# A change to a kernel

A Trainium2 kernel in Tile. Each change is traced through the code before it is run; then its result is given, and at the end why.

## The inputs

From the reference program:

~~~python
D_MODEL = 1024
BATCH = 1
SEQ = 1024
DEPTH = 1
N_META = 16
CHUNK = 128
META_PAD = (-N_META) % CHUNK
RET_HEADS = 8
RET_DK = 64
RET_DV = 128
RET_QK_W = RET_HEADS * RET_DK
RET_V_W = RET_HEADS * RET_DV
MLA_HEADS = 8
MLA_Q_RANK = 384
MLA_KV_RANK = 256
MLA_NOPE = 64
MLA_ROPE = 32
MLA_DV = 64
MLA_QK = MLA_NOPE + MLA_ROPE
D_FF = ((-(-8 * D_MODEL // 3) + 255) // 256) * 256
ROPE_BASE = 10000.0
RMS_EPS = 1e-6
GN_EPS = 1e-5
SPLIT_SIZES = (RET_QK_W, RET_QK_W, RET_V_W, RET_V_W, MLA_Q_RANK, MLA_KV_RANK, MLA_ROPE, D_MODEL, D_MODEL)
SPLIT_IDX = tuple(int(s) for s in np.cumsum(SPLIT_SIZES)[:-1])
D_IN = int(sum(SPLIT_SIZES))
kernel_name = "hybrid_retention_mla_gated_encoder"
_drawn_inputs = setup_inputs
def setup_inputs(seed: int = 0) -> dict:
    key = jax.random.key(seed)
    ks = jax.random.split(key, 24)
    f32 = jnp.float32
    def nrm(k, shape, fan_in):
        return jax.random.normal(k, shape, f32) * (fan_in ** -0.5)
    def gain(k, shape):
        return 1.0 + 0.02 * jax.random.normal(k, shape, f32)
    h_idx = jnp.arange(RET_HEADS, dtype=f32)
    gamma = 1.0 - 2.0 ** (-5.0 - h_idx)
    decay_base = jnp.log(-jnp.log(gamma))
    return {
        'x': jax.random.normal(ks[0], (BATCH, SEQ, D_MODEL), f32),
        'meta_tokens': jax.random.normal(ks[1], (N_META, D_MODEL), f32),
        'norm_mix_w': gain(ks[2], (DEPTH, D_MODEL)),
        'w_in': nrm(ks[3], (DEPTH, D_MODEL, D_IN), D_MODEL),
        'ret_decay_fwd': decay_base[None] + 0.05 * jax.random.normal(ks[4], (DEPTH, RET_HEADS), f32),
        'ret_decay_bwd': decay_base[None] + 0.05 * jax.random.normal(ks[5], (DEPTH, RET_HEADS), f32),
        'ret_gn_w': gain(ks[6], (DEPTH, RET_V_W)),
        'w_ret_out': nrm(ks[7], (DEPTH, RET_V_W, D_MODEL), RET_V_W),
        'mla_q_norm_w': gain(ks[8], (DEPTH, MLA_Q_RANK)),
        'w_uq': nrm(ks[9], (DEPTH, MLA_Q_RANK, MLA_HEADS * MLA_QK), MLA_Q_RANK),
        'mla_kv_norm_w': gain(ks[10], (DEPTH, MLA_KV_RANK)),
        'w_uk': nrm(ks[11], (DEPTH, MLA_KV_RANK, MLA_HEADS * MLA_NOPE), MLA_KV_RANK),
        'w_uv': nrm(ks[12], (DEPTH, MLA_KV_RANK, MLA_HEADS * MLA_DV), MLA_KV_RANK),
        'w_mla_out': nrm(ks[13], (DEPTH, MLA_HEADS * MLA_DV, D_MODEL), MLA_HEADS * MLA_DV),
        'w_o': nrm(ks[14], (DEPTH, D_MODEL, D_MODEL), D_MODEL),
        'norm_ffn_w': gain(ks[15], (DEPTH, D_MODEL)),
        'w_ffn_gate': nrm(ks[16], (DEPTH, D_MODEL, D_FF), D_MODEL),
        'w_ffn_up': nrm(ks[17], (DEPTH, D_MODEL, D_FF), D_MODEL),
        'w_ffn_down': nrm(ks[18], (DEPTH, D_FF, D_MODEL), D_FF),
        'norm_final_w': gain(ks[19], (D_MODEL,)),
    }
def setup_inputs(seed=0):
    import zlib
    import numpy as np
    out = dict(_drawn_inputs(seed))
    spreads = {}
    factors = {'norm_mix_w': 3.718,
     'ret_gn_w': 7.971,
     'mla_q_norm_w': 8.0,
     'mla_kv_norm_w': 8.0,
     'norm_ffn_w': 12.805,
     'norm_final_w': 8.057}
    for name, (base, spread) in spreads.items():
        noise = np.random.default_rng([zlib.crc32(name.encode()), seed]).standard_normal(out[name].shape)
        drawn = base * np.exp(spread * noise) if base else spread * noise
        out[name] = __import__('jax').numpy.asarray(drawn.astype(out[name].dtype))
    for name, factor in factors.items():
        out[name] = (out[name] * factor).astype(out[name].dtype)
    return out
~~~

## The kernel

This version passes the check below.

~~~python
from contextlib import ExitStack
import numpy as np
import concourse.bass as bass
import concourse.tile as tile
from concourse import mybir
from concourse.masks import make_identity
F32 = mybir.dt.float32
F32R = mybir.dt.float32r
AF = mybir.ActivationFunctionType
ALU = mybir.AluOpType
AX = mybir.AxisListType
PSUM = bass.MemoryType.PSUM
DRAM = bass.MemoryType.DRAM
P = 128
D = 1024
S = 1024
NM = 16
L = S + NM
H = 8
DFF = 2816
NF = DFF // P
KT = D // P
NB = S // P
EPS = 1e-6
GN_EPS = 1e-5
RCH = ((0, 512), (512, 512))
ACH = ((0, 348), (348, 346), (694, 346))
FG = ((0, 6), (6, 6), (12, 5), (17, 5))
C_MIX, C_FFN, C_FIN, C_GN, C_QN, C_KVN = 0, 8, 16, 24, 32, 35
NCOL = 37
def build(nc, tc, A, out, stop=None, dbg=None):
    top = ExitStack()
    pe, act, dve, pool = nc.tensor, nc.scalar, nc.vector, nc.gpsimd
    count = [0]
    def mk(pl, shape, tag, dt=F32):
        count[0] += 1
        return pl.tile(list(shape), dt, tag=tag, name=f"{tag}_{count[0]}")
    def sb(ctx, name, bufs=1, side=None, space=None):
        kw = {"reuse_waits": "tile"}
        if side:
            kw["side"] = side
        if space is not None:
            kw["space"] = space
            if space == DRAM:
                kw = {"space": space}
        return ctx.enter_context(tc.tile_pool(name=name, bufs=bufs, **kw))
    load = nc.sync.dma_start
    store = nc.sync.dma_start
    def f(t):
        return t.bitcast(F32)
    cp = sb(top, "const")
    dram = sb(top, "scratch", space=DRAM)
    ident = mk(cp, (P, P), "ident")
    make_identity(nc, ident)
    ones = mk(cp, (P, 1), "ones")
    pool.memset(ones, 1.0)
    eps_c = mk(cp, (P, 1), "eps")
    pool.memset(eps_c, EPS)
    gneps_c = mk(cp, (P, 1), "gneps")
    pool.memset(gneps_c, GN_EPS)
    cols = mk(cp, (P, NCOL), "cols")
    load(cols, A["cols"])
    rstd = mk(cp, (P, NB + 1), "rstd")
    rst2 = mk(cp, (P, NB + 1), "rst2")
    z_d = mk(dram, (H, P, S), "z_d")
    r_d = mk(dram, (KT, P, S), "r_d")
    s_d = mk(dram, (KT, P, S), "s_d")
    o_d = mk(dram, (4, P, S), "o_d")
    l_d = mk(dram, (H, NB, P), "l_d")
    def column(c):
        return cols[:, c : c + 1]
    def weights(pl, src, n, tag="w"):
        raw = mk(pl, (P, n), tag + "r")
        load(raw, src)
        hi = mk(pl, (P, n), tag + "h", F32R)
        lo = mk(pl, (P, n), tag + "l", F32R)
        act.copy(hi, raw)
        dve.tensor_sub(lo, raw, f(hi))
        return hi, lo
    def mm3(ps, sh, sl, mh, ml, start, stop):
        pe.matmul(ps, sh, mh, start=start, stop=False)
        pe.matmul(ps, sh, ml, start=False, stop=False)
        pe.matmul(ps, sl, mh, start=False, stop=stop)
    def gemm(ps, w, xs, kt, lo, n):
        wh, wl = w
        for k in range(kt):
            ks = slice(k * P, (k + 1) * P)
            xh, xl = xs[k]
            mm3(ps, wh[:, ks], wl[:, ks], xh[:, lo : lo + n], xl[:, lo : lo + n], k == 0, k == kt - 1)
    def token_sums(ps, sq, lo, blocks):
        for b in blocks:
            n = P if b < NB else NM
            pe.matmul(ps[:n, b : b + 1], sq[:, b * P - lo : b * P - lo + n], ones, start=True, stop=True)
    def both(fn, blocks):
        fn(P, slice(blocks[0], min(blocks[-1] + 1, NB)))
        if blocks[-1] == NB:
            fn(NM, slice(NB, NB + 1))
    def spread(pspool, tag, dst, col, blocks, lo=0, engine=None):
        for g in range(0, len(blocks), 4):
            bl = blocks[g : g + 4]
            ps = mk(pspool, (P, 512), tag)
            w = 0
            for b in bl:
                n = P if b < NB else NM
                pe.matmul(ps[:, w : w + n], col[:n, b : b + 1].broadcast_to([n, P]), ident[:n, :n], start=True, stop=True)
                w += n
            s0 = bl[0] * P - lo
            act.copy(dst[:, s0 : s0 + w], ps[:, :w])
    right = ExitStack()
    with ExitStack() as c1:
        wp = sb(c1, "w1", 3)
        up = sb(c1, "u")
        rbp = sb(c1, "rb")
        pm = sb(c1, "ps_mm", 4, space=PSUM)
        pc = sb(c1, "ps_core", 1, space=PSUM)
        uh = [mk(up, (P, L), f"uh{k}", F32R) for k in range(KT)]
        ul = [mk(up, (P, L), f"ul{k}", F32R) for k in range(KT)]
        u = list(zip(uh, ul))
        rstd_b = mk(rbp, (P, L), "rstd_b")
        with ExitStack() as c2:
            tb = sb(c2, "tables")
            dec = mk(tb, (P, 2 * H), "dec")
            dmat = [mk(tb, (P, P), f"dmat{h}") for h in range(H)]
            tf = [mk(tb, (P, P), f"tf{p}") for p in range(4)]
            tbk = [mk(tb, (P, P), f"tbk{p}") for p in range(4)]
            kwf = mk(tb, (P, H), "kwf")
            kwb = mk(tb, (P, H), "kwb")
            kwm = mk(tb, (P, H), "kwm")
            gch = mk(tb, (P, H), "gch")
            cosf = mk(tb, (P, L), "cosf")
            sinf = mk(tb, (P, L), "sinf")
            c3 = ExitStack()
            cw = sb(c3, "start", 1)
            cw2 = sb(c3, "start2", 2)
            idx = mk(cw, (P, 4 * P + 3), "idx")
            def rv_weights(p):
                return [weights(wp, A["w_rv"][p, :, i * 1024 : (i + 1) * 1024], 1024) for i in range(2)]
            def rv_block(ps, w, b, ks, n):
                for k in ks:
                    wh, wl = w[k // 4]
                    c = slice((k % 4) * 256, (k % 4) * 256 + 256)
                    t = slice(b * P, b * P + n)
                    mm3(ps[:n, :256], uh[k][:, t], ul[k][:, t], wh[:, c], wl[:, c], k == 0, k == KT - 1)
            def rv_out(v, ps, b, n):
                act.mul(v[:n, b, :], ps[:n, :256], rstd[:n, b : b + 1])
            ssa = mk(cw, (P, L), "ssa")
            ssb = mk(cw, (P, L), "ssb")
            w_rv0 = None
            early = [mk(pm, (P, 512), "mm") for _ in range(4)]
            for k in range(KT):
                xk = mk(cw2, (P, L), "xk")
                load(xk, A["xT"][k])
                if k == 0:
                    w_rv0 = rv_weights(0)
                act.mul(uh[k], xk, column(C_MIX + k))
                dve.scalar_tensor_tensor(ul[k], xk, column(C_MIX + k), f(uh[k]), ALU.mult, ALU.subtract)
                acc = ssa if k % 2 == 0 else ssb
                if k < 2:
                    act.square(acc, xk)
                else:
                    sq = mk(cw2, (P, L), "sq")
                    act.square(sq, xk)
                    pool.tensor_add(acc, acc, sq)
                for b in range(4):
                    rv_block(early[b], w_rv0, b, [k], P)
            pool.tensor_add(ssa, ssa, ssb)
            ps = mk(pc, (P, 512), "tr")
            token_sums(ps, ssa, 0, range(NB + 1))
            def fin(n, bs):
                act.activation(rst2[:n, bs], ps[:n, bs], AF.Sqrt, bias=eps_c[:n], scale=1.0 / D)
                dve.reciprocal(rstd[:n, bs], rst2[:n, bs])
                dve.tensor_mul(rst2[:n, bs], rstd[:n, bs], rstd[:n, bs])
            both(fin, range(NB + 1))
            spread(pc, "u", rstd_b, rstd, list(range(NB + 1)))
            load(idx, A["idx"])
            load(dec, A["dec"].broadcast_to([P, 2 * H]))
            load(cosf, A["cR"])
            load(sinf, A["sR"])
            dve.tensor_mul(cosf, cosf, rstd_b)
            dve.tensor_mul(sinf, sinf, rstd_b)
            act.activation(dec, dec, AF.Exp)
            dve.tensor_scalar(dec, dec, -1.0, None, ALU.mult)
            ip, im = idx[:, 0:P], idx[:, P : 2 * P]
            rowf, rowb = idx[:, 2 * P : 3 * P], idx[:, 3 * P : 4 * P]
            for h in range(H):
                lf, lb = dec[:, h : h + 1], dec[:, H + h : H + h + 1]
                t = mk(cw2, (P, P), "dt")
                dve.tensor_scalar(t, ip, lf, None, ALU.mult)
                dve.scalar_tensor_tensor(t, im, lb, t, ALU.mult, ALU.add)
                act.activation(t, t, AF.Exp)
                dve.tensor_scalar(dmat[h], t, 0.125, None, ALU.mult)
                act.activation(kwf[:, h : h + 1], idx[:, 4 * P : 4 * P + 1], AF.Exp, scale=lf)
                act.activation(kwb[:, h : h + 1], idx[:, 4 * P + 1 : 4 * P + 2], AF.Exp, scale=lb)
                act.activation(kwm[:NM, h : h + 1], idx[:NM, 4 * P + 2 : 4 * P + 3], AF.Exp, scale=lf[:NM])
                hs = slice((h % 2) * 64, (h % 2) * 64 + 64)
                act.activation(tf[h // 2][hs], rowf[hs], AF.Exp, scale=lf[hs])
                act.activation(tbk[h // 2][hs], rowb[hs], AF.Exp, scale=lb[hs])
            act.activation(gch[0:64], dec[0:64, 0:H], AF.Exp, scale=float(P))
            act.activation(gch[64:128], dec[64:128, H : 2 * H], AF.Exp, scale=float(P))
            dve.tensor_scalar(kwf, kwf, 0.125, None, ALU.mult)
            dve.tensor_scalar(kwb, kwb, 0.125, None, ALU.mult)
            dve.tensor_scalar(kwm[:NM], kwm[:NM], 0.125, None, ALU.mult)
            c3.close()
            cw = sb(c2, "core", 1)
            cw2 = sb(c2, "core2", 2)
            def project_v(p):
                v = mk(cw2, (P, NB + 1, 256), "v")
                w = w_rv0 if p == 0 else rv_weights(p)
                for b in range(NB + 1):
                    n = P if b < NB else NM
                    if p == 0 and b < 4:
                        t = early[b]
                    else:
                        t = mk(pm, (P, 512), "mm")
                        rv_block(t, w, b, range(KT), n)
                    rv_out(v, t, b, n)
                return v
            def project_rope(m, dst, chunks):
                w = weights(wp, A["w_in"][m], D)
                for lo, n in chunks:
                    ps = mk(pm, (P, 512), "mm")
                    gemm(ps[:, :n], w, u, KT, lo, n)
                    sw = mk(cw2, (P, 512), "sw")
                    for a, b in ((0, 32), (32, 0), (64, 96), (96, 64)):
                        act.copy(sw[a : a + 32, :n], ps[b : b + 32, :n])
                    c = slice(lo, lo + n)
                    dve.tensor_mul(dst[:, c], ps[:, :n], cosf[:, c])
                    dve.tensor_mul(sw[:, :n], sw[:, :n], sinf[:, c])
                    pool.tensor_add(dst[:, c], dst[:, c], sw[:, :n])
            def project_gate(m, dst):
                w = weights(wp, A["w_in"][m], D)
                for lo, n in RCH:
                    ps = mk(pm, (P, 512), "mm")
                    gemm(ps, w, u, KT, lo, n)
                    t = mk(cw2, (P, 512), "sw")
                    dve.tensor_mul(t, ps, rstd_b[:, lo : lo + n])
                    act.activation(dst[:, lo : lo + n], t, AF.Silu)
            def core(p, v, rq, rk, sil):
                kw = mk(cw, (P, NB, 2, P), "kw")
                km = mk(cw, (P, 2, 64), "km")
                for g in range(2):
                    ps = mk(pc, (P, 4, P), "tr")
                    for c in range(4):
                        pe.transpose(ps[:, c, :], rk[:, (4 * g + c) * P : (4 * g + c + 1) * P], ident)
                    for h in range(2):
                        hh = 2 * p + h
                        src = ps[:, :, h * 64 : h * 64 + 64]
                        act.mul(kw[:, 4 * g : 4 * g + 4, h, 0:64], src, kwf[:, hh : hh + 1])
                        dve.tensor_scalar(kw[:, 4 * g : 4 * g + 4, h, 64:128], src, kwb[:, hh : hh + 1], None, ALU.mult)
                ps = mk(pc, (P, 4, P), "tr")
                pe.transpose(ps[:NM, 0, :], rk[:, S:L], ident)
                for h in range(2):
                    hh = 2 * p + h
                    act.mul(km[:NM, h, :], ps[:NM, 0, h * 64 : h * 64 + 64], kwm[:NM, hh : hh + 1])
                for h in range(2):
                    hh = 2 * p + h
                    hs = slice(h * 64, h * 64 + 64)
                    vs = slice(h * P, (h + 1) * P)
                    qw = mk(cw2, (P, NB, P), "qw")
                    rq3 = rq[hs].rearrange("p (c i) -> p c i", i=P)
                    pool.tensor_mul(qw[0:64], rq3, tf[p][hs].unsqueeze(1).broadcast_to([64, NB, P]))
                    pool.tensor_mul(qw[64:128], rq3, tbk[p][hs].unsqueeze(1).broadcast_to([64, NB, P]))
                    st = mk(cw2, (P, NB, P), "st")
                    um = mk(pc, (P, 4, P), "tr")
                    pe.matmul(um[:64, 0, :], km[:NM, h, :], v[:NM, NB, vs], start=True, stop=True)
                    act.copy(st[0:64, 0, :], um[:64, 0, :])
                    pool.memset(st[64:128, NB - 1, :], 0.0)
                    ups = [mk(pc, (P, 4, P), f"u{'' if g == 0 else 1}") for g in range(2)]
                    for c in range(NB):
                        pe.matmul(ups[c // 4][:, c % 4, :], kw[:, c, h, :], v[:, c, vs], start=True, stop=True)
                    g64f, g64b = gch[0:64, hh : hh + 1], gch[64:128, hh : hh + 1]
                    for c in range(NB - 1):
                        dve.scalar_tensor_tensor(
                            st[0:64, c + 1, :], st[0:64, c, :], g64f, ups[c // 4][0:64, c % 4, :], ALU.mult, ALU.add)
                        b = NB - 1 - c
                        dve.scalar_tensor_tensor(
                            st[64:128, b - 1, :], st[64:128, b, :], g64b, ups[b // 4][64:128, b % 4, :], ALU.mult, ALU.add)
                    for g in range(2):
                        sc = mk(pc, (P, 4, P), "tr")
                        for c in range(4):
                            t = slice((4 * g + c) * P, (4 * g + c + 1) * P)
                            pe.matmul(sc[:, c, :], rk[hs, t], rq[hs, t], start=True, stop=True)
                        a = mk(cw2, (P, 4, P), "a")
                        dve.tensor_mul(a, sc, dmat[hh].unsqueeze(1).broadcast_to([P, 4, P]))
                        y = mk(pc, (P, 4, P), "y")
                        for c in range(4):
                            b = 4 * g + c
                            pe.matmul(y[:, c, :], a[:, c, :], v[:, b, vs], start=True, stop=False)
                            pe.matmul(y[:, c, :], qw[:, b, :], st[:, b, :], start=False, stop=True)
                        bn = mk(cw2, (P, 4, 6), "bn")
                        mv = mk(cw2, (P, 4, 2), "mv")
                        sd = mk(cw2, (P, 4), "sd")
                        for c in range(4):
                            dve.bn_stats(bn[:, c, :], y[:, c, :])
                            dve.bn_aggr(mv[:, c, :], bn[:, c, :])
                        act.activation(sd, mv[:, :, 1], AF.Sqrt, bias=gneps_c)
                        dve.reciprocal(sd, sd)
                        yn = mk(cw2, (P, 4, P), "yn")
                        for c in range(4):
                            dve.tensor_scalar(yn[:, c, :], y[:, c, :], mv[:, c, 0:1], sd[:, c : c + 1], ALU.subtract, ALU.mult)
                        yt = mk(pc, (P, 4, P), "tr")
                        for c in range(4):
                            pe.transpose(yt[:, c, :], yn[:, c, :], ident)
                        zt = mk(cw2, (P, 4 * P), "zt")
                        dve.scalar_tensor_tensor(
                            zt, yt.rearrange("p c i -> p (c i)"), column(C_GN + hh), sil[h][:, g * 512 : g * 512 + 512],
                            ALU.mult, ALU.mult)
                        store(z_d[hh, :, g * 512 : g * 512 + 512], zt)
            for p in range(4):
                v = project_v(p)
                rq = mk(cw2, (P, S), "rq")
                rk = mk(cw2, (P, L), "rk")
                project_rope(p, rq, RCH)
                project_rope(4 + p, rk, ACH)
                sil = []
                for h in range(2):
                    t = mk(cw, (P, S), f"sil{h}")
                    project_gate(8 + 2 * p + h, t)
                    sil.append(t)
                core(p, v, rq, rk, sil)
        with ExitStack() as c2:
            gp = sb(c2, "gates", 2)
            zp = sb(c2, "z")
            z = []
            for k in range(KT):
                raw = mk(gp, (P, S), "zraw")
                load(raw, z_d[k])
                zh = mk(zp, (P, S), f"zh{k}", F32R)
                zl = mk(zp, (P, S), f"zl{k}", F32R)
                act.copy(zh, raw)
                pool.tensor_sub(zl, raw, f(zh))
                z.append((zh, zl))
            def gate(m, lo, n):
                ps = mk(pm, (P, 512), "mm")
                gemm(ps, m, u, KT, lo, n)
                t = mk(gp, (P, 512), "gt")
                dve.tensor_mul(t, ps, rstd_b[:, lo : lo + n])
                g = mk(gp, (P, 512), "g", F32)
                act.activation(g, t, AF.Sigmoid)
                return g
            for m in range(KT):
                w = weights(wp, A["w_in"][24 + m], D)
                for lo, n in RCH:
                    store(s_d[m, :, lo : lo + n], gate(w, lo, n))
            for m in range(KT):
                w = weights(wp, A["w_in"][16 + m], D)
                wo = weights(wp, A["w_ro"][m], D)
                for lo, n in RCH:
                    g = gate(w, lo, n)
                    ps = mk(pm, (P, 512), "mm")
                    gemm(ps, wo, z, KT, lo, n)
                    dve.tensor_mul(g, ps, g)
                    store(r_d[m, :, lo : lo + n], g)
        ap = sb(right, "latent", 1, side="right")
        cq = [(mk(ap, (P, S), f"cqh{k}", F32R), mk(ap, (P, S), f"cql{k}", F32R)) for k in range(3)]
        ckv = [(mk(ap, (P, L), f"ckh{k}", F32R), mk(ap, (P, L), f"ckl{k}", F32R)) for k in range(2)]
        krh, krl = mk(ap, (48, L), "krh", F32R), mk(ap, (48, L), "krl", F32R)
        vt = mk(ap, (P, NB + 1, H, P), "vt", F32R)
        sq_c = mk(ap, (P, NB + 1), "sq_c")
        skv_c = mk(ap, (P, NB + 1), "skv_c")
        with ExitStack() as c2:
            lp = sb(c2, "lat", 1)
            def latent(m0, nk, dst, chunks, cw0, width, col, post, blocks):
                ss = mk(lp, (P, width), "ss")
                for k in range(nk):
                    w = weights(wp, A["w_in"][m0 + k], D)
                    for lo, n in chunks:
                        c = slice(lo, lo + n)
                        ps = mk(pm, (P, 512), "mm")
                        gemm(ps[:, :n], w, u, KT, lo, n)
                        hi, low = dst[k]
                        act.mul(hi[:, c], ps[:, :n], column(cw0 + k))
                        dve.scalar_tensor_tensor(low[:, c], ps[:, :n], column(cw0 + k), f(hi)[:, c], ALU.mult, ALU.subtract)
                        if k == 0:
                            act.square(ss[:, c], ps[:, :n])
                        else:
                            t = mk(lp, (P, 512), "lsq")
                            act.square(t[:, :n], ps[:, :n])
                            pool.tensor_add(ss[:, c], ss[:, c], t[:, :n])
                ps = mk(pc, (P, 512), "tr")
                token_sums(ps, ss, 0, blocks)
                def fin(n, bs):
                    dve.scalar_tensor_tensor(col[:n, bs], ps[:n, bs], 1.0 / (nk * P), rst2[:n, bs], ALU.mult, ALU.mult)
                    act.activation(col[:n, bs], col[:n, bs], AF.Sqrt, bias=eps_c[:n])
                    dve.reciprocal(col[:n, bs], col[:n, bs])
                    dve.scalar_tensor_tensor(col[:n, bs], col[:n, bs], post, rstd[:n, bs], ALU.mult, ALU.mult)
                both(fin, blocks)
            latent(35, 2, ckv, ACH, C_KVN, L, skv_c, 1.0, range(NB + 1))
            wkr = weights(wp, A["w_kr"], KT * 48)
            for lo, n in ACH:
                c = slice(lo, lo + n)
                ps = mk(pm, (P, 512), "mm")
                for k in range(KT):
                    ks = slice(k * 48, (k + 1) * 48)
                    mm3(ps[:48, :n], wkr[0][:, ks], wkr[1][:, ks], uh[k][:, c], ul[k][:, c], k == 0, k == KT - 1)
                cm, sm = mk(lp, (NM, 348), "cm"), mk(lp, (NM, 348), "sm")
                load(cm[:, :n], A["cM"][:NM, c])
                load(sm[:, :n], A["sM"][:NM, c])
                kr = mk(lp, (48, 348), "kr")
                pool.memset(kr, 0.0)
                k1, k2 = mk(lp, (NM, 348), "k1"), mk(lp, (NM, 348), "k2")
                dve.tensor_mul(k1[:, :n], ps[0:16, :n], rstd_b[0:16, c])
                dve.tensor_mul(k2[:, :n], ps[32:48, :n], rstd_b[32:48, c])
                ta, tb_ = mk(lp, (NM, 348), "ta"), mk(lp, (NM, 348), "tb")
                dve.tensor_mul(ta[:, :n], k1[:, :n], cm[:, :n])
                dve.tensor_mul(tb_[:, :n], k2[:, :n], sm[:, :n])
                dve.tensor_sub(kr[0:16, :n], ta[:, :n], tb_[:, :n])
                ta, tb_ = mk(lp, (NM, 348), "ta"), mk(lp, (NM, 348), "tb")
                dve.tensor_mul(ta[:, :n], k1[:, :n], sm[:, :n])
                dve.tensor_mul(tb_[:, :n], k2[:, :n], cm[:, :n])
                dve.tensor_add(kr[32:48, :n], ta[:, :n], tb_[:, :n])
                act.copy(krh[:, c], kr[:, :n])
                dve.tensor_sub(krl[:, c], kr[:, :n], f(krh)[:, c])
            latent(32, 3, cq, RCH, C_QN, S, sq_c, 96.0**-0.5, range(NB))
            wuv = weights(wp, A["w_uv"], D)
            for b in range(NB + 1):
                n = P if b < NB else NM
                t = slice(b * P, b * P + n)
                ps = mk(pm, (P, 512), "mm")
                for k in range(2):
                    ks = slice(k * 512, (k + 1) * 512)
                    mm3(ps[:n], ckv[k][0][:, t], ckv[k][1][:, t], wuv[0][:, ks], wuv[1][:, ks], k == 0, k == 1)
                ps3 = ps[:n].rearrange("p (h d) -> p h d", d=64)
                act.mul(vt[:n, b, :, 0:64], ps3, skv_c[:n, b : b + 1])
                dve.scalar_tensor_tensor(
                    vt[:n, b, :, 64:128], ps3, skv_c[:n, b : b + 1], f(vt)[:n, b, :, 0:64], ALU.mult, ALU.subtract)
    with ExitStack() as c1:
        qk = sb(c1, "qk", 2)
        wa = sb(c1, "wa", 2)
        ps_s = sb(c1, "ps_s", 4, space=PSUM)
        ps_t = sb(c1, "ps_t", 2, space=PSUM)
        ps_o = sb(c1, "ps_o", 1, space=PSUM)
        ps_m = sb(c1, "ps_m", 1, space=PSUM)
        qr_d = [[mk(dram, (P, S), f"qr{i}{j}") for j in range(2)] for i in range(2)]
        with ExitStack() as c2:
            rp = sb(c2, "rope", 1)
            rp2 = sb(c2, "rope2", 2)
            wx = [weights(wa, A["w_uq"][4 + i], 384, "q") for i in range(2)]
            for lo, n in RCH:
                c = slice(lo, lo + n)
                cm, sm = mk(rp, (P, 512), "qcm"), mk(rp, (P, 512), "qsm")
                load(cm, A["cM"][:, c])
                load(sm, A["sM"][:, c])
                xx = []
                for i in range(2):
                    ps = mk(ps_m, (P, 512), "m")
                    gemm(ps, wx[i], cq, 3, lo, n)
                    t = mk(rp, (P, 512), f"x{i}")
                    act.copy(t, ps)
                    xx.append(t)
                for i in range(2):
                    ta, tb_ = mk(rp, (P, 512), "ra"), mk(rp, (P, 512), "rb_")
                    dve.tensor_mul(ta, xx[i], cm)
                    pool.tensor_mul(tb_, xx[1 - i], sm)
                    (dve.tensor_add if i else dve.tensor_sub)(ta, ta, tb_)
                    hi, lw = mk(rp2, (P, 512), "rh", F32R), mk(rp2, (P, 512), "rl", F32R)
                    act.copy(hi, ta)
                    dve.tensor_sub(lw, ta, f(hi))
                    store(qr_d[i][0][:, c], f(hi))
                    store(qr_d[i][1][:, c], f(lw))
        w1 = sb(c1, "att1", 1)
        w2 = sb(c1, "att2", 2)
        ptp = sb(c1, "pt", 2)
        skv_b = mk(w1, (P, L), "skv_b")
        spread(ps_t, "t", skv_b, skv_c, list(range(NB + 1)))
        def heads(p):
            wq = weights(wa, A["w_uq"][p], 384, "q")
            wk = weights(wa, A["w_uk"][p], 256, "k")
            qs, ks = [], []
            for h in range(2):
                hh = 2 * p + h
                q = [mk(qk, (96, S), f"q{j}", F32R) for j in range(2)]
                k = [mk(qk, (96, L), f"k{j}", F32R) for j in range(2)]
                for j, kj in enumerate((krh, krl)):
                    load(f(k[j])[64:80], f(kj)[0:16])
                    load(f(k[j])[80:96], f(kj)[32:48])
                    for i in range(2):
                        load(f(q[j])[64 + 16 * i : 80 + 16 * i], qr_d[i][j][hh * 16 : hh * 16 + 16])
                qs.append(q)
                ks.append(k)
            for lo, n in ACH:
                c = slice(lo, lo + n)
                ps = mk(ps_m, (P, 512), "m")
                gemm(ps[:, :n], wk, ckv, 2, lo, n)
                for h in range(2):
                    hs = slice(64 * h, 64 * h + 64)
                    kf = mk(w2, (64, 348), "kf")
                    dve.tensor_mul(kf[:, :n], ps[hs, :n], skv_b[hs, c])
                    act.copy(ks[h][0][0:64, c], kf[:, :n])
                    pool.tensor_sub(ks[h][1][0:64, c], kf[:, :n], f(ks[h][0])[0:64, c])
            for lo, n in RCH:
                c = slice(lo, lo + n)
                ps = mk(ps_m, (P, 512), "m")
                gemm(ps, wq, cq, 3, lo, n)
                for h in range(2):
                    hs = slice(64 * h, 64 * h + 64)
                    act.copy(qs[h][0][0:64, c], ps[hs])
                    dve.tensor_sub(qs[h][1][0:64, c], ps[hs], f(qs[h][0])[0:64, c])
            return qs, ks
        def attend(hh, q, k):
            ou = mk(w2, (64, S), "ou")
            sums = mk(w2, (P, NB, 3), "sums")
            for qc in range(4):
                pth = mk(ptp, (P, NB + 1, 256), "pth", F32R)
                ptl = mk(ptp, (P, NB + 1, 256), "ptl", F32R)
                tm = None
                prs = []
                for s in range(2):
                    qb = 2 * qc + s
                    t = slice(qb * P, (qb + 1) * P)
                    mx = mk(w2, (P, 3), "mx")
                    nm = mk(w2, (P, 2), "nm")
                    pr = mk(w2, (P, L), "pr")
                    sps = []
                    for j, (lo, n) in enumerate(ACH):
                        ps = mk(ps_s, (P, 512), "s")
                        c = slice(lo, lo + n)
                        mm3(ps[:, :n], q[0][:, t], q[1][:, t], k[0][:, c], k[1][:, c], True, True)
                        dve.reduce_max(mx[:, j : j + 1], ps[:, :n], axis=AX.X)
                        sps.append(ps)
                    dve.tensor_reduce(nm[:, 0:1], mx, axis=AX.X, op=ALU.max, negate=True)
                    dve.tensor_mul(nm[:, 1:2], nm[:, 0:1], sq_c[:, qb : qb + 1])
                    for j, (lo, n) in enumerate(ACH):
                        act.activation(pr[:, lo : lo + n], sps[j][:, :n], AF.Exp, bias=nm[:, 1:2],
                                       scale=sq_c[:, qb : qb + 1], accum_out=sums[:, qb, j : j + 1])
                    prs.append(pr)
                    for g in range(2):
                        tp = mk(ps_t, (P, 4, P), "t")
                        for i in range(4):
                            b = 4 * g + i
                            pe.transpose(tp[:, i, :], pr[:, b * P : (b + 1) * P], ident)
                        d = (slice(None), slice(4 * g, 4 * g + 4), slice(s * P, (s + 1) * P))
                        act.copy(pth[d], tp)
                        dve.tensor_sub(ptl[d], tp, f(pth)[d])
                tm = mk(ps_t, (P, 4, P), "t")
                for s in range(2):
                    pe.transpose(tm[:NM, s, :], prs[s][:, S:L], ident)
                tmf = tm[:NM, 0:2, :].rearrange("p s i -> p (s i)")
                act.copy(pth[:NM, NB, :], tmf)
                dve.tensor_sub(ptl[:NM, NB, :], tmf, f(pth)[:NM, NB, :])
                po = mk(ps_o, (P, 512), "o")
                for b in range(NB + 1):
                    n = P if b < NB else NM
                    for x, j in ((pth, 0), (ptl, 1)):
                        pe.matmul(po[:, :256], vt[:n, b, hh, :], x[:n, b, :], start=(b == 0 and j == 0), stop=(b == NB and j == 1))
                tmp = mk(w2, (64, 256), "ot")
                act.copy(tmp, po[64:128, :256])
                dve.tensor_add(ou[:, qc * 256 : qc * 256 + 256], po[0:64, :256], tmp)
            sm = mk(w2, (P, NB), "sm")
            dve.tensor_reduce(sm, sums, axis=AX.X, op=ALU.add)
            dve.reciprocal(sm, sm)
            tp = mk(ps_t, (P, 4, P), "t")
            pe.transpose(tp[:NB, 0, :], sm, ident)
            rr = mk(w2, (NB, P), "rr")
            act.copy(rr, tp[:NB, 0, :])
            store(l_d[hh], rr)
            lb = mk(w1, (64, S), "lb")
            load(lb, l_d[hh].rearrange("b i -> (b i)").unsqueeze(0).broadcast_to([64, S]))
            pool.tensor_mul(ou, ou, lb)
            store(o_d[hh // 2, (hh % 2) * 64 : (hh % 2) * 64 + 64, :], ou)
        for p in range(4):
            qs, ks = heads(p)
            for h in range(2):
                attend(2 * p + h, qs[h], ks[h])
    right.close()
    with ExitStack() as c1:
        wp = sb(c1, "w3", 3)
        hp = sb(c1, "h2")
        h2 = [[mk(hp, (P, 512), f"h2{m}{c}") for c in range(2)] for m in range(KT)]
        pm = sb(c1, "ps_mm3", 6, space=PSUM)
        pr_ = sb(c1, "ps_r3", 2, space=PSUM)
        r2c = mk(hp, (P, NB + 1), "r2c")
        rs2_b = mk(hp, (P, S), "rs2_b")
        slot = sb(c1, "slot", 56)
        t3 = sb(c1, "t3", 2)
        ssum = [mk(hp, (P, 512), f"ssum{c}") for c in range(2)]
        def slots():
            return mk(slot, (P, 512), "slot", F32R), mk(slot, (P, 512), "slot", F32R)
        def gemm_s(ps, w, xs, kt, c):
            wh, wl = w
            for k in range(kt):
                ks = slice(k * P, (k + 1) * P)
                xh, xl = xs[k][c]
                mm3(ps, wh[:, ks], wl[:, ks], xh, xl, k == 0, k == kt - 1)
        o = []
        for k in range(4):
            oc = []
            for c in range(2):
                raw = mk(t3, (P, 512), "ta3")
                load(raw, o_d[k, :, c * 512 : c * 512 + 512])
                oh, ol = slots()
                act.copy(oh, raw)
                dve.tensor_sub(ol, raw, f(oh))
                oc.append((oh, ol))
            o.append(oc)
        mg = []
        for m in range(KT):
            w = weights(wp, A["w_mo"][m], 512)
            mc = []
            for c in range(2):
                cs = slice(c * 512, c * 512 + 512)
                sg, r = mk(t3, (P, 512), "tb3"), mk(t3, (P, 512), "tc3")
                load(sg, s_d[m, :, cs])
                load(r, r_d[m, :, cs])
                ps = mk(pm, (P, 512), "mm")
                gemm_s(ps, w, o, 4, c)
                dve.tensor_mul(sg, ps, sg)
                pool.tensor_add(r, r, sg)
                gh, gl = slots()
                act.copy(gh, r)
                dve.tensor_sub(gl, r, f(gh))
                mc.append((gh, gl))
            mg.append(mc)
        def norm_cols(ss_c, c, dst):
            ps = mk(pr_, (P, 512), "r3")
            bl = range(4 * c, 4 * c + 4)
            token_sums(ps, ss_c, c * 512, bl)
            bs = slice(4 * c, 4 * c + 4)
            act.activation(r2c[:, bs], ps[:, bs], AF.Sqrt, bias=eps_c, scale=1.0 / D)
            dve.reciprocal(r2c[:, bs], r2c[:, bs])
            spread(pr_, "r3", dst, r2c, list(bl))
        u2 = [[None, None] for _ in range(KT)]
        for c in range(2):
            for m in range(KT):
                w = weights(wp, A["w_o"][m], D)
                xk = mk(t3, (P, 512), "ta3")
                load(xk, A["xT"][m, :, c * 512 : c * 512 + 512])
                ps = mk(pm, (P, 512), "mm")
                gemm_s(ps, w, mg, KT, c)
                dve.tensor_add(h2[m][c], ps, xk)
                hi, lw = slots()
                act.mul(hi, h2[m][c], column(C_FFN + m))
                dve.scalar_tensor_tensor(lw, h2[m][c], column(C_FFN + m), f(hi), ALU.mult, ALU.subtract)
                u2[m][c] = (hi, lw)
                if m == 0:
                    act.square(ssum[c], h2[m][c])
                else:
                    t = mk(t3, (P, 512), "tc3")
                    act.square(t, h2[m][c])
                    pool.tensor_add(ssum[c], ssum[c], t)
            norm_cols(ssum[c], c, rs2_b)
        for gi, (g0, gn) in enumerate(FG):
            hid = []
            for j in range(g0, g0 + gn):
                wg = weights(wp, A["w_g"][j], D)
                wu = weights(wp, A["w_u"][j], D)
                hc = []
                for c in range(2):
                    cs = slice(c * 512, c * 512 + 512)
                    pg = mk(pm, (P, 512), "mm")
                    gemm_s(pg, wg, u2, KT, c)
                    pu = mk(pm, (P, 512), "mm")
                    gemm_s(pu, wu, u2, KT, c)
                    tg, tu = mk(t3, (P, 512), "ta3"), mk(t3, (P, 512), "tb3")
                    dve.tensor_mul(tg, pg, rs2_b[:, cs])
                    act.activation(tg, tg, AF.Silu)
                    dve.tensor_mul(tu, pu, rs2_b[:, cs])
                    pool.tensor_mul(tu, tu, tg)
                    hh, hl = slots()
                    act.copy(hh, tu)
                    dve.tensor_sub(hl, tu, f(hh))
                    hc.append((hh, hl))
                hid.append(hc)
            last = gi == len(FG) - 1
            order = [(m, c) for c in range(2) for m in range(KT)] if last else [(m, c) for m in range(KT) for c in range(2)]
            w, wm = None, None
            for m, c in order:
                if w is None or wm != m:
                    w, wm = weights(wp, A["w_d"][m, :, g0 * P : (g0 + gn) * P], gn * P), m
                ps = mk(pm, (P, 512), "mm")
                gemm_s(ps, w, hid, gn, c)
                dve.tensor_add(h2[m][c], ps, h2[m][c])
                if last:
                    if m == 0:
                        act.square(ssum[c], h2[m][c])
                    else:
                        t = mk(t3, (P, 512), "tc3")
                        act.square(t, h2[m][c])
                        pool.tensor_add(ssum[c], ssum[c], t)
                    if m == KT - 1:
                        norm_cols(ssum[c], c, rs2_b)
                        for i in range(KT):
                            cs = slice(c * 512, c * 512 + 512)
                            dve.scalar_tensor_tensor(h2[i][c], h2[i][c], column(C_FIN + i), rs2_b[:, cs], ALU.mult, ALU.mult)
                            store(out[i, :, cs], h2[i][c])
    top.close()
def _tiles(w):
    k, m = w.shape
    return w.reshape(k // P, P, m // P, P).transpose(2, 1, 0, 3).reshape(m // P, P, k)
def host_arrays(inp):
    g = {n: np.asarray(a) for n, a in inp.items()}
    x = g["x"][0]
    w_in = g["w_in"][0]
    cut = np.cumsum([512, 512, 1024, 1024, 384, 256, 32, 1024, 1024])[:-1]
    rq, rk, rv, rg, wcq, wckv, wkr, wg1, wg2 = np.split(w_in, cut, axis=1)
    a = {}
    a["xT"] = np.concatenate([x, g["meta_tokens"]], axis=0).T.reshape(KT, P, L)
    a["w_in"] = np.concatenate([_tiles(t) for t in (rq, rk, rg, wg1, wg2, wcq, wckv)], axis=0)
    a["w_rv"] = rv.reshape(KT, P, 4, 256).transpose(2, 1, 0, 3).reshape(4, P, KT * 256)
    pad = np.zeros((D, 16), np.float32)
    a["w_kr"] = np.concatenate([wkr[:, :16], pad, wkr[:, 16:]], axis=1).reshape(KT, P, 48).transpose(1, 0, 2).reshape(P, KT * 48)
    a["w_ro"] = _tiles(g["w_ret_out"][0])
    a["w_mo"] = _tiles(g["w_mla_out"][0])
    a["w_o"] = _tiles(g["w_o"][0])
    uq = g["w_uq"][0].reshape(384, H, 96)
    a["w_uq"] = _tiles(np.concatenate(
        [uq[:, :, :64].reshape(384, 512), uq[:, :, 64:80].reshape(384, P), uq[:, :, 80:].reshape(384, P)], axis=1))
    a["w_uk"] = _tiles(g["w_uk"][0])
    a["w_uv"] = g["w_uv"][0].reshape(2, P, 512).transpose(1, 0, 2).reshape(P, 1024)
    a["w_g"] = _tiles(g["w_ffn_gate"][0])
    a["w_u"] = _tiles(g["w_ffn_up"][0])
    a["w_d"] = _tiles(g["w_ffn_down"][0])
    vec = [g[n].reshape(-1) for n in ("norm_mix_w", "norm_ffn_w", "norm_final_w", "ret_gn_w", "mla_q_norm_w", "mla_kv_norm_w")]
    a["cols"] = np.concatenate(vec).reshape(NCOL, P).T
    a["dec"] = np.concatenate([g["ret_decay_fwd"].reshape(-1), g["ret_decay_bwd"].reshape(-1)]).reshape(1, 2 * H)
    pos = np.concatenate([np.arange(NM, L), np.arange(NM)]).astype(np.float32)
    def rot(half):
        inv = np.float32(10000.0) ** (-np.arange(half, dtype=np.float32) / np.float32(half))
        ang = inv.astype(np.float32)[:, None] * pos[None, :]
        return np.cos(ang).astype(np.float32), np.sin(ang).astype(np.float32)
    c, s = rot(32)
    a["cR"] = np.concatenate([c, c, c, c], axis=0)
    a["sR"] = np.concatenate([-s, s, -s, s], axis=0)
    c, s = rot(16)
    a["cM"] = np.tile(c, (H, 1))
    a["sM"] = np.tile(s, (H, 1))
    i = np.arange(P, dtype=np.float32)
    rel = i[None, :] - i[:, None]
    one = np.ones((P, 1), np.float32)
    a["idx"] = np.concatenate(
        [np.maximum(rel, 0), np.maximum(-rel, 0), one * (i + 1)[None], one * (P - i)[None],
         (P - 1 - i)[:, None], i[:, None], (NM - 1 - i)[:, None]], axis=1).astype(np.float32)
    return {n: np.ascontiguousarray(t, dtype=np.float32) for n, t in a.items()}
def kernel(**inputs):
    import concourse.bacc as bacc
    from concourse.bass_utils import run_bass_kernel_spmd
    arrays = host_arrays(inputs)
    nc = bacc.Bacc("TRN2", target_bir_lowering=False, num_devices=1)
    aps = {n: nc.dram_tensor("in_" + n, a.shape, mybir.dt.from_np(a.dtype), kind="ExternalInput").ap() for n, a in arrays.items()}
    out = nc.dram_tensor("out_y", (KT, P, S), F32, kind="ExternalOutput").ap()
    with tile.TileContext(nc) as tc:
        build(nc, tc, aps, out)
    r = run_bass_kernel_spmd(nc, [{"in_" + n: a for n, a in arrays.items()}], core_ids=[0])
    y = np.asarray(r.results[0]["out_y"])
    return np.ascontiguousarray(y.reshape(D, S).T).reshape(1, S, D)
~~~

## The check

Each version is built for the chip and then run in the instruction-level simulator with its race detector on. The run must end, and the outputs must be finite and agree with the reference within bounds. A version can fail by a data race, a semaphore race, a deadlock, NaN or inf, wrong values, a read of memory that it has not written, or a refusal by the build. The simulator fills memory that was never written with NaN and refuses most reads of bytes that still belong to an earlier tile. Tile gives a tile its slot at its first write; tiles of one tag take their slots in the order in which the code first writes them, while other ready work may be reordered; a deadlock over slots is found when the kernel is built. The race detector takes semaphore waits and drains, with what follows from them, as order. Queue order serves between TensorE's matmuls and transposes, except in the row-tile case below; on another engine it does not order a compute instruction's write after an earlier compute instruction's read, whatever the distance. It also counts as data races, when nothing orders them, two engines on one PSUM bank and 32-partition quadrant, reads included; two matmuls from different row tiles of one tiling mode into one bank and quadrant; and two Pool instructions in which different Q7 cores both read or both write the same 16 partitions, the cores being counted from each operand's start partition. A wait on an engine's compute instruction covers its earlier compute instructions. Most reads of SBUF or PSUM bytes last written under another tensor's name are refused, padding included.

## Change 1, to the kernel above

~~~diff
--- before.py
+++ after.py
@@ -133,8 +133,8 @@
             cw = sb(c3, "start", 1)
             cw2 = sb(c3, "start2", 2)
             idx = mk(cw, (P, 4 * P + 3), "idx")
-            def rv_weights(p):
-                return [weights(wp, A["w_rv"][p, :, i * 1024 : (i + 1) * 1024], 1024) for i in range(2)]
+            def rv_weights(p, i):
+                return weights(wp, A["w_rv"][p, :, i * 1024 : (i + 1) * 1024], 1024)
             def rv_block(ps, w, b, ks, n):
                 for k in ks:
                     wh, wl = w[k // 4]
@@ -143,35 +143,37 @@
                     mm3(ps[:n, :256], uh[k][:, t], ul[k][:, t], wh[:, c], wl[:, c], k == 0, k == KT - 1)
             def rv_out(v, ps, b, n):
                 act.mul(v[:n, b, :], ps[:n, :256], rstd[:n, b : b + 1])
-            ssa = mk(cw, (P, L), "ssa")
-            ssb = mk(cw, (P, L), "ssb")
-            w_rv0 = None
-            early = [mk(pm, (P, 512), "mm") for _ in range(4)]
+            w_rv0 = []
+            early = [mk(pc, (P, 2, 256), t) for t in ("tr", "u", "u1", "y")]
+            ps = mk(pm, (P, 512), "mm")
             for k in range(KT):
                 xk = mk(cw2, (P, L), "xk")
                 load(xk, A["xT"][k])
-                if k == 0:
-                    w_rv0 = rv_weights(0)
+                if k % 4 == 0:
+                    w_rv0.append(rv_weights(0, k // 4))
                 act.mul(uh[k], xk, column(C_MIX + k))
                 dve.scalar_tensor_tensor(ul[k], xk, column(C_MIX + k), f(uh[k]), ALU.mult, ALU.subtract)
-                acc = ssa if k % 2 == 0 else ssb
-                if k < 2:
-                    act.square(acc, xk)
-                else:
-                    sq = mk(cw2, (P, L), "sq")
-                    act.square(sq, xk)
-                    pool.tensor_add(acc, acc, sq)
-                for b in range(4):
-                    rv_block(early[b], w_rv0, b, [k], P)
-            pool.tensor_add(ssa, ssa, ssb)
-            ps = mk(pc, (P, 512), "tr")
-            token_sums(ps, ssa, 0, range(NB + 1))
+                sq = mk(cw2, (P, L), "sq")
+                act.square(sq, xk)
+                wh, wl = w_rv0[k // 4]
+                c = slice((k % 4) * 256, (k % 4) * 256 + 256)
+                for b in range(NB):
+                    t = slice(b * P, b * P + P)
+                    e = early[b // 2][:, b % 2, :]
+                    s = k == 0 and b % 2 == 0
+                    pe.matmul(e, uh[k][:, t], wh[:, c], start=s, stop=False, skip_group_check=True)
+                    pe.matmul(e, uh[k][:, t], wl[:, c], start=False, stop=False, skip_group_check=True)
+                    pe.matmul(e, ul[k][:, t], wh[:, c], start=False, stop=k == KT - 1, skip_group_check=True)
+                for b in range(NB + 1):
+                    n = P if b < NB else NM
+                    pe.matmul(ps[:n, b : b + 1], sq[:, b * P : b * P + n], ones, start=k == 0 and b == 0,
+                              stop=k == KT - 1, skip_group_check=True)
             def fin(n, bs):
                 act.activation(rst2[:n, bs], ps[:n, bs], AF.Sqrt, bias=eps_c[:n], scale=1.0 / D)
                 dve.reciprocal(rstd[:n, bs], rst2[:n, bs])
                 dve.tensor_mul(rst2[:n, bs], rstd[:n, bs], rstd[:n, bs])
             both(fin, range(NB + 1))
-            spread(pc, "u", rstd_b, rstd, list(range(NB + 1)))
+            spread(pm, "mm", rstd_b, rstd, list(range(NB + 1)))
             load(idx, A["idx"])
             load(dec, A["dec"].broadcast_to([P, 2 * H]))
             load(cosf, A["cR"])
@@ -205,11 +207,11 @@
             cw2 = sb(c2, "core2", 2)
             def project_v(p):
                 v = mk(cw2, (P, NB + 1, 256), "v")
-                w = w_rv0 if p == 0 else rv_weights(p)
+                w = w_rv0 if p == 0 else [rv_weights(p, i) for i in range(2)]
                 for b in range(NB + 1):
                     n = P if b < NB else NM
-                    if p == 0 and b < 4:
-                        t = early[b]
+                    if p == 0 and b < NB:
+                        t = early[b // 2][:, b % 2, :]
                     else:
                         t = mk(pm, (P, 512), "mm")
                         rv_block(t, w, b, range(KT), n)
@@ -352,9 +354,10 @@
                     dve.tensor_mul(g, ps, g)
                     store(r_d[m, :, lo : lo + n], g)
         ap = sb(right, "latent", 1, side="right")
+        wa = sb(right, "wa", 1, side="right")
         cq = [(mk(ap, (P, S), f"cqh{k}", F32R), mk(ap, (P, S), f"cql{k}", F32R)) for k in range(3)]
         ckv = [(mk(ap, (P, L), f"ckh{k}", F32R), mk(ap, (P, L), f"ckl{k}", F32R)) for k in range(2)]
-        krh, krl = mk(ap, (48, L), "krh", F32R), mk(ap, (48, L), "krl", F32R)
+        kr_d = [mk(dram, (48, L), f"kr{j}") for j in range(2)]
         vt = mk(ap, (P, NB + 1, H, P), "vt", F32R)
         sq_c = mk(ap, (P, NB + 1), "sq_c")
         skv_c = mk(ap, (P, NB + 1), "skv_c")
@@ -409,8 +412,11 @@
                 dve.tensor_mul(ta[:, :n], k1[:, :n], sm[:, :n])
                 dve.tensor_mul(tb_[:, :n], k2[:, :n], cm[:, :n])
                 dve.tensor_add(kr[32:48, :n], ta[:, :n], tb_[:, :n])
-                act.copy(krh[:, c], kr[:, :n])
-                dve.tensor_sub(krl[:, c], kr[:, :n], f(krh)[:, c])
+                krh, krl = mk(lp, (48, 348), "krh", F32R), mk(lp, (48, 348), "krl", F32R)
+                act.copy(krh, kr)
+                dve.tensor_sub(krl, kr, f(krh))
+                store(kr_d[0][:, c], f(krh)[:, :n])
+                store(kr_d[1][:, c], f(krl)[:, :n])
             latent(32, 3, cq, RCH, C_QN, S, sq_c, 96.0**-0.5, range(NB))
             wuv = weights(wp, A["w_uv"], D)
             for b in range(NB + 1):
@@ -425,9 +431,8 @@
                 dve.scalar_tensor_tensor(
                     vt[:n, b, :, 64:128], ps3, skv_c[:n, b : b + 1], f(vt)[:n, b, :, 0:64], ALU.mult, ALU.subtract)
     with ExitStack() as c1:
-        qk = sb(c1, "qk", 2)
-        wa = sb(c1, "wa", 2)
-        ps_s = sb(c1, "ps_s", 4, space=PSUM)
+        qk = sb(c1, "qk", 3)
+        ps_s = sb(c1, "ps_s", 2, space=PSUM)
         ps_t = sb(c1, "ps_t", 2, space=PSUM)
         ps_o = sb(c1, "ps_o", 1, space=PSUM)
         ps_m = sb(c1, "ps_m", 1, space=PSUM)
@@ -460,6 +465,7 @@
                     store(qr_d[i][1][:, c], f(lw))
         w1 = sb(c1, "att1", 1)
         w2 = sb(c1, "att2", 2)
+        w3 = sb(c1, "att3", 3)
         ptp = sb(c1, "pt", 2)
         skv_b = mk(w1, (P, L), "skv_b")
         spread(ps_t, "t", skv_b, skv_c, list(range(NB + 1)))
@@ -471,9 +477,9 @@
                 hh = 2 * p + h
                 q = [mk(qk, (96, S), f"q{j}", F32R) for j in range(2)]
                 k = [mk(qk, (96, L), f"k{j}", F32R) for j in range(2)]
-                for j, kj in enumerate((krh, krl)):
-                    load(f(k[j])[64:80], f(kj)[0:16])
-                    load(f(k[j])[80:96], f(kj)[32:48])
+                for j in range(2):
+                    load(f(k[j])[64:80], kr_d[j][0:16])
+                    load(f(k[j])[80:96], kr_d[j][32:48])
                     for i in range(2):
                         load(f(q[j])[64 + 16 * i : 80 + 16 * i], qr_d[i][j][hh * 16 : hh * 16 + 16])
                 qs.append(q)
@@ -499,7 +505,7 @@
             return qs, ks
         def attend(hh, q, k):
             ou = mk(w2, (64, S), "ou")
-            sums = mk(w2, (P, NB, 3), "sums")
+            sums = mk(w2, (P, NB), "sums")
             for qc in range(4):
                 pth = mk(ptp, (P, NB + 1, 256), "pth", F32R)
                 ptl = mk(ptp, (P, NB + 1, 256), "ptl", F32R)
@@ -508,21 +514,18 @@
                 for s in range(2):
                     qb = 2 * qc + s
                     t = slice(qb * P, (qb + 1) * P)
-                    mx = mk(w2, (P, 3), "mx")
-                    nm = mk(w2, (P, 2), "nm")
-                    pr = mk(w2, (P, L), "pr")
-                    sps = []
-                    for j, (lo, n) in enumerate(ACH):
-                        ps = mk(ps_s, (P, 512), "s")
-                        c = slice(lo, lo + n)
-                        mm3(ps[:, :n], q[0][:, t], q[1][:, t], k[0][:, c], k[1][:, c], True, True)
-                        dve.reduce_max(mx[:, j : j + 1], ps[:, :n], axis=AX.X)
-                        sps.append(ps)
-                    dve.tensor_reduce(nm[:, 0:1], mx, axis=AX.X, op=ALU.max, negate=True)
-                    dve.tensor_mul(nm[:, 1:2], nm[:, 0:1], sq_c[:, qb : qb + 1])
-                    for j, (lo, n) in enumerate(ACH):
-                        act.activation(pr[:, lo : lo + n], sps[j][:, :n], AF.Exp, bias=nm[:, 1:2],
-                                       scale=sq_c[:, qb : qb + 1], accum_out=sums[:, qb, j : j + 1])
+                    mx = mk(w3, (P, 2), "mx")
+                    nm = mk(w3, (P, 1), "nm")
+                    pr = mk(w3, (P, L), "pr")
+                    for j in range(2):
+                        ps = mk(ps_s, (P, 2, 512), "s")
+                        for i in range(2):
+                            c = slice(j * 520 + i * 260, j * 520 + i * 260 + 260)
+                            mm3(ps[:, i, :260], q[0][:, t], q[1][:, t], k[0][:, c], k[1][:, c], True, True)
+                        dve.tensor_scalar(pr[:, j * 520 : j * 520 + 520].rearrange("p (i n) -> p i n", n=260), ps[:, :, :260],
+                                          sq_c[:, qb : qb + 1], None, ALU.mult, ALU.max, accum_out=mx[:, j : j + 1])
+                    dve.tensor_reduce(nm, mx, axis=AX.X, op=ALU.max, negate=True)
+                    act.activation(pr, pr, AF.Exp, bias=nm, accum_out=sums[:, qb : qb + 1])
                     prs.append(pr)
                     for g in range(2):
                         tp = mk(ps_t, (P, 4, P), "t")
@@ -547,8 +550,7 @@
                 act.copy(tmp, po[64:128, :256])
                 dve.tensor_add(ou[:, qc * 256 : qc * 256 + 256], po[0:64, :256], tmp)
             sm = mk(w2, (P, NB), "sm")
-            dve.tensor_reduce(sm, sums, axis=AX.X, op=ALU.add)
-            dve.reciprocal(sm, sm)
+            dve.reciprocal(sm, sums)
             tp = mk(ps_t, (P, 4, P), "t")
             pe.transpose(tp[:NB, 0, :], sm, ident)
             rr = mk(w2, (NB, P), "rr")
@@ -558,10 +560,13 @@
             load(lb, l_d[hh].rearrange("b i -> (b i)").unsqueeze(0).broadcast_to([64, S]))
             pool.tensor_mul(ou, ou, lb)
             store(o_d[hh // 2, (hh % 2) * 64 : (hh % 2) * 64 + 64, :], ou)
+        qs, ks = heads(0)
         for p in range(4):
-            qs, ks = heads(p)
-            for h in range(2):
-                attend(2 * p + h, qs[h], ks[h])
+            attend(2 * p, qs[0], ks[0])
+            nxt = heads(p + 1) if p < 3 else None
+            attend(2 * p + 1, qs[1], ks[1])
+            if nxt:
+                qs, ks = nxt
     right.close()
     with ExitStack() as c1:
         wp = sb(c1, "w3", 3)
~~~

### Trace

1. Hunks in order.
 - `rv_weights(p, i)` loads one half per call.
 - `ssa`/`ssb` go. `early` becomes four one-bank tiles in `pc`, tags `tr`, `u`, `u1`, `y`. The squares are summed by PE into `ps`, tag `mm`, and `spread` moves to `pm`.
 - `project_v` takes blocks 0-7 from `early`.
 - `wa` is opened on the right side with 1 buffer, and the `c1` pool `wa` with 2 buffers goes.
 - `krh`/`krl` become (48, 348) tiles in `lp`, stored to `kr_d`; `heads` loads from there.
 - `qk` has 3 buffers. `ps_s` has 2 slots of two banks. `w3` is new.
 - Softmax scales in a DVE `tensor_scalar` with max `accum_out`, then takes one Exp.
 - `heads(p + 1)` moves between the two `attend` calls.

2. Does one start per bank serve two blocks? At k=0, b=0 starts bank `tr` and clears its bits over four quadrants. b=1 has start=False on columns 256-511, finds clear bits and overwrites. At k=3 and k=7 both halves add, and stop comes at k=7. The first matmuls of b=0 and b=1 write one bank of one tile, where Tile keeps their queue order, and PE starts and completes matmuls in order, so the clear comes first. The per-column bit rule of the Trainium skill's PSUM page closes this.

3. Square sums: `ps` starts only at k=0, b=0. Columns 1-7 overwrite, then add. Column 8 has n=16, writes only quadrant 0, and `fin(NM, ...)` reads only 16 partitions. `sq` has two slots, each released after its nine matmuls. The sums are complete at k=7, before the Sqrt.

4. PSUM tags: `pc` holds four banks and `pm` four. `ps` takes one `mm`, `spread` three (groups of 4, 4 and 1 blocks), and block 8 reuses the first after `fin`. The `early` tiles are released by `rv_out`, before `core` writes `tr`. `w_rv0` holds two of three `wp` slots until block 8. No cycle here.

5. Key rope part: `pool.memset(kr, 0.0)` covers all 348 columns on every trip, so the full-width `act.copy(krh, kr)` reads written bytes even when n=346. Stores cover 0-347, 348-693 and 694-1039 of `kr_d`. `heads` loads rows 0:16 and 32:48, all stored under that name. This closes.

6. Attention PSUM: 2 slots × 2 banks for `s`, 2 for `t`, 1 for `o` and 1 for `m` make 8. Halves [0, 260) of each bank are written and `ps[:, :, :260]` reads just those. `j * 520 + i * 260 + 260` ends at 1040. The scaled maximum equals the maximum of the scaled scores, and `bias=nm` with the default scale matches. `sums` has one column per block, so the removed reduce is not missed.

7. `wa` with one buffer. The unchanged rope line is `wx = [weights(wa, A["w_uq"][4 + i], 384, "q") for i in range(2)]`. Each call makes tiles of tags `qr`, `qh`, `ql`. Previously two slots per tag held both weights. Now each tag has one. Can the second weight wait for the first?
 - `wx[0]` takes the `qh` slot at `act.copy(hi, raw)`.
 - `wx[1]`'s `hi` wants the same slot, so it waits until the last reader of `wx[0]` is done.
 - Readers of `wx[0]` are `gemm(ps, wx[i], cq, 3, lo, n)` at i=0 for lo=0 and again for lo=512.
 So the first write of `wx[1]` waits for the gemm of (lo=512, i=0).

8. Can that gemm run early? Its output is `mk(ps_m, (P, 512), "m")`, in a pool with one slot. First writes of tag `m` follow code order: (0, i=0), (0, i=1), (512, i=0), (512, i=1). The second of them needs `wx[1]`. Hence:
 - (512, i=0) waits for `m` of (0, i=1) to be written and released by `act.copy(t, ps)`;
 - (0, i=1) waits for `wx[1]`'s `hi`;
 - `wx[1]`'s `hi` waits for (512, i=0) to finish reading `wx[0]`.
 The ring is closed. Reordering of other ready work cannot open it, because every edge is a slot or a data dependency.

9. Do later `wa` users have the same trouble? In `heads`, `wq` has tag `q` and `wk` has tag `k`, one live tile each, and the next `heads` call waits only for the finished gemms. These close. The ring lies only in the rope block, before any attention.

10. `qk` with 3 slots: two heads of p hold two; `heads(1)` head 0 takes the third, and head 1 takes the slot freed by `attend(0)`. `attend(1)` follows `heads(1)`, whose gemm on `ps_m` writes both heads, needing only `attend(0)` to be done. No cycle.

11. Space, attention phase, in bytes per partition: const 896; right `ap` 78208 and `wa` 7680; `qk` 49536; `att1` 8256; `att2` 14208; `att3` 12672; `pt` 36864. The sum is 208320, below about 208 KiB.

12. Space, latent phase: const 896, right 85888, `w1` 36864, `u` 66560, `rb` 4160, and `lp` with `ss` 4160, `lsq` 2048 and nine tiles of 1408. That gives 213248 with 32-byte padding and the whole of `wa` reserved from its opening, 256 above 212992. Unpadded it is 212896, just under that figure. The Trainium skill's SBUF page gives the limit only as about 208 KiB, and `wa` has no tile until this phase is over. A refusal for space is possible but hangs on how the pool is reserved.

13. Weighing: the numerical and PSUM changes close. The riskiest of them is the shared start per bank, closed by the bit rule. The ring of steps 7 and 8 stands on every schedule that reaches the rope block. The space excess of step 12 is a narrow rival that depends on rounding and reservation. The forecast is a deadlock over slots found at build time.

Verdict before the run: it deadlocks (chance of passing: 3 in 100).

### Result

The version was refused by the build.

~~~text
ValueError: Not enough space for pool "lat" with 18.4375 kb per partition, max_allocated=0 in MemoryType.SB. There was 18.03125 kb per partition left
  Pool allocated at kernel.py:46
  line 747, in kernel: build(nc, tc, aps, out)
  line 691, in build: top.close()
~~~

## Trying a fix

Step 12 found the space fault: its `lp` sum of 4160 + 2048 + 9 × 1408 is 18880 bytes, the message's 18.4375 kb for "lat", and 18.03125 kb is 18464, so 416 bytes are short. Steps 7 and 8 found the slot ring in the rope block that this refusal hides.

~~~diff
--- before.py
+++ after.py
@@ -402,5 +402,5 @@
                 kr = mk(lp, (48, 348), "kr")
                 pool.memset(kr, 0.0)
-                k1, k2 = mk(lp, (NM, 348), "k1"), mk(lp, (NM, 348), "k2")
+                k1, k2 = mk(lp, (NM, 348), "lsq"), mk(lp, (NM, 348), "k2")
                 dve.tensor_mul(k1[:, :n], ps[0:16, :n], rstd_b[0:16, c])
                 dve.tensor_mul(k2[:, :n], ps[32:48, :n], rstd_b[32:48, c])
@@ -441,5 +441,5 @@
             rp = sb(c2, "rope", 1)
             rp2 = sb(c2, "rope2", 2)
-            wx = [weights(wa, A["w_uq"][4 + i], 384, "q") for i in range(2)]
+            wx = [weights(rp, A["w_uq"][4 + i], 384, f"wx{i}") for i in range(2)]
             for lo, n in RCH:
                 c = slice(lo, lo + n)
~~~

`k1` shares the slot of `lsq`, whose uses lie before and after the key rope loop, so "lat" falls by 1408 to 17472 bytes, inside 18464. Both rope weights get their own tags in `rp`: 9216 bytes more, where about 156800 are in use. That opens the ring, and attention stays at 208320. `wa` keeps its place and single buffer. What remains is a fault in the new softmax or start flags that the build hid. Chance of passing: 82 in 100.

The patched version passed the check.

The pass confirms that "lat" now fits and that no slot ring remains. It also shows that the try named only a risk where it said "What remains is a fault": the check found no fault in the new softmax or the start flags. No run tested the `wx` hunk alone, and the patched version was not run on a chip. The patch cures the fault. It gives up some overlap: `k1` waits for the last `lsq` before it, and the rope weights can no longer load into `wa` before `rp` opens. Opening `wa` after `lat` closes would also free the space.

## Why change 1 failed

The deciding rule is that a pool must fit in full beside every open pool, with each tile padded to 32 bytes per partition. The padding is a documented allocation rule, and the build applies the fit.

Before the change no `wa` was open in this phase, and `krh`/`krl` lay in `ap`. Moving them freed 8320 bytes there, but `wa` took 7680 and "lat" grew by 2816, a net growth of 2176.

The ring's rule is that a live tile cannot share its only slot with one that its last reader waits for. Two slots per tag in `wa` kept both rope weights apart before. No run showed a deadlock, because the space refusal came first.

On a chip. The build refuses this version, so no program exists and nothing reaches a chip.

The trace in hindsight. Step 13 went wrong in ranking. Step 12 had the right pool and tiles and a total above the limit, but step 13 called the excess "a narrow rival that depends on rounding and reservation". Padding is how the allocator sizes tiles, and the room left in the message fits only with `wa` already counted. With padding and the printed order of the pools, the excess was visible beforehand. It was 256 bytes by that count against 416 in the message; the printed lines do not explain the other 160.

Step 13 also let a slot ring outrank a space refusal without asking which the build meets first. The ring of steps 7 and 8 looks sound but was never run by itself. The patched version does not have it: the tag `f"wx{i}"` in `rp` gives each weight its own slots.

To carry over. When a change opens a pool earlier or moves tiles into a short-lived pool, add up all the open pools with padded tile sizes, counting a pool in full from its opening. If that sum passes the limit, forecast the space refusal ahead of a slot deadlock.
